# A change to a kernel

A Trainium2 kernel in raw Bass. Each change is traced through the code before it is run; then its result is given, and at the end why.

## The inputs

From the reference program:

~~~python
D_MODEL = 2048
BATCH = 1
SEQ = 256
DEPTH = 1
DEC_BATCH = 8
DEC_SEQ = 8
PAST_LEN = 2048
PAGE_SIZE = 128
CONV_W = D_MODEL // 4
NSA_W = D_MODEL // 2
MLSTM_W = D_MODEL // 4
MIX_W = CONV_W + NSA_W + MLSTM_W
CONV_K = 3
HEAD_DIM = 64
NSA_HEADS = NSA_W // HEAD_DIM
NSA_KV_HEADS = 4
NSA_GROUP = NSA_HEADS // NSA_KV_HEADS
CMP_STRIDE = 16
CMP_BLOCK = 2 * CMP_STRIDE
SEL_BLOCK = 64
SEL_TOPN = 16
WINDOW = 512
SEL_QBLOCK = 64
WIN_QBLOCK = 128
MLSTM_HEADS = 4
MLSTM_DH = MLSTM_W // MLSTM_HEADS
MLSTM_CHUNK = 64
PEER_HEADS = 8
PEER_NKEYS = 128
PEER_EXPERTS = PEER_NKEYS * PEER_NKEYS
PEER_DKEY = 256
PEER_TOPK = 16
PEER_TBLOCK = 128
RMS_EPS = 1e-6
MASK_BIG = 1e9
SPLIT_SIZES = (CONV_W, CONV_W, CONV_W, NSA_W, 6 * NSA_KV_HEADS * HEAD_DIM, 3 * NSA_HEADS,
               MLSTM_W, MLSTM_W, MLSTM_W, MLSTM_W, MLSTM_HEADS, MLSTM_HEADS)
IN_COLS = sum(SPLIT_SIZES)
kernel_name = 'hymba_conv_nsa_mlstm_peer_step'
~~~

The reference program's inputs, by name, type and shape:

~~~text
x_prompt: float32 [1, 256, 2048]
x_sample: float32 [8, 8, 2048]
cache_nsa_kv: float32 [1, 160, 128, 4, 4, 64]
state_win_kv: float32 [1, 8, 512, 2, 4, 64]
state_conv: float32 [1, 8, 2, 512]
state_mlstm_C: float32 [1, 8, 4, 128, 128]
state_mlstm_n: float32 [1, 8, 4, 128]
state_mlstm_m: float32 [1, 8, 4]
page_table: int32 [8, 16]
norm1_g: float32 [1, 2048]
w_in: float32 [1, 2048, 6200]
conv_w: float32 [1, 3, 512]
mlstm_gate_b: float32 [1, 2, 4]
mlstm_norm_g: float32 [1, 512]
w_out: float32 [1, 2048, 2048]
norm2_g: float32 [1, 2048]
peer_wq: float32 [1, 2048, 2048]
peer_subkeys: float32 [1, 8, 2, 128, 128]
peer_u: float32 [1, 16384, 2048]
peer_v: float32 [1, 16384, 2048]
final_norm_g: float32 [2048]
~~~

## The kernel

This version passes the check below. Parts that the changes do not touch are left out, as marked.

~~~python
from contextlib import ExitStack
import numpy as np
import concourse.bass as bass
from concourse import mybir
F32 = mybir.dt.float32
I32 = mybir.dt.int32
BF16 = mybir.dt.bfloat16
U32 = mybir.dt.uint32
ALU = mybir.AluOpType
ACT = mybir.ActivationFunctionType
AX = mybir.AxisListType.X
P = 128
D = 2048
SEQ, DEC_B, DEC_S = 256, 8, 8
# ... lines 15 to 19 left out
WIN = 512
# ... lines 21 to 33 left out
ZC = 6200
TILES = 3
ROWS = [128, 128, 64]
KT = D // P
# ... lines 38 to 41 left out
KS = KT // NSLOT
# ... lines 43 to 66 left out
    before = [slot[:p].count(b) for p, b in enumerate(slot)]
# ... lines 68 to 115 left out
def bc(ap, shape):
    return ap.to_broadcast(shape)
def hybrid_step(nc, at, ncol, const, x_prompt, x_sample, cache_nsa_kv, state_win_kv, state_conv, state_mlstm_C,
                state_mlstm_n, state_mlstm_m, page_table, norm1_g, w_in, conv_w, mlstm_gate_b, mlstm_norm_g,
                w_out, norm2_g, peer_wq, peer_subkeys, peer_u, peer_v, final_norm_g,
                y_prompt, y_sample, p_rows, p_win, p_conv, p_C, p_n, p_m,
                s_rows, s_win, s_conv, s_C, s_n, s_m,
                new_kv, conv_ext, branch_out, x1_rows, z_rows):
    with ExitStack() as ctx:
        def sem(name):
            return ctx.enter_context(nc.semaphore(name))
# ... lines 127 to 132 left out
        R_X = R_PROD + D // 2
        R_XT = R_X + D
        R_Y = R_XT + D
        R_SKT = R_Y + D
        R_RING = R_SKT + D
        R_Z = R_RING + NSLOT * KS * WC
# ... lines 139 to 147 left out
        X, XT, Y = mem(R_X, D), mem3(R_XT, KT, P), mem(R_Y, D)
        QP = mem3(R_Y, 16, P)
        RING = mem(R_RING, NSLOT * KS * WC).rearrange("p (s k n) -> p s k n", s=NSLOT, k=KS)
        TAILW = mem3(R_RING, KT, TAIL)
        Z = [mem(R_Z, ZC), mem(R_Z + ZC, ZC), mem(R_Z, ZC)]
        G2B = [z[:, 0:D] for z in Z]
        XS, XTS = mem(R_Z + ZC, D), mem3(R_X + 1024, KT, 64)
# ... lines 155 to 160 left out
        ACC = [mem(R_ACC, D), mem(R_Z + ZC, D), X]
# ... lines 162 to 218 left out
            return small(a * b).rearrange("p (a b) -> p a b", a=a)
        G1T, G2T, GB = small(KT), small(KT), small(8)
        ss, rstd = small(4), small(4)
        WAITED = small(1)
        GATE = small(48)
        PT_ROW = small(128).bitcast(I32)
        smx, ssum, srec = small(4), small(4), small(4)
        blk, blkw, blkb, top8 = small(33), small(33), small(33), small(8)
        pmx, psm, pfac = small3(2, 4), small3(2, 4), small3(2, 4)
        cmx, csm = small(16), small(16)
        ILOG, FLOG, BCUM, GLOG, MMAX, MT1, MT2, MLAST, MNEW, WL, SSQ, BM = (small3(TILES, MH) for _ in range(12))
        M0, M0B, DEN, EX, QN = small(MH), small(MH), small(2), small(2), small(8)
        DECD, DECB = small3(MH, DEC_B), small3(MH, DEC_B)
        NT, NO = small(32), small(36)
        EIDX, GG = small3(TILES, EXPERTS).bitcast(I32), small3(TILES, EXPERTS)
        DOTS = small(EXPERTS)
# ... lines 235 to 241 stand in the diff
        ld_xs, a_zs, st_z, ld_z = sem("sample_x_in"), sem("sample_z_staged"), sem("sample_z_stored"), sem("sample_z_in")
        st_kv, st_out = sem("new_kv_stored"), sem("outputs_stored")
        t_qk, v_qk = sem("qk_transposed"), sem("qkt_stored")
        pages_in, pv_in, win_in, vnew_in = sem("pages_in"), sem("page_values_in"), sem("window_in"), sem("new_values_in")
        v_qb, t_cmp, a_cmp, t_kt, a_kt = sem("qb_ready"), sem("cmp_kv_done"), sem("cmp_kv_stored"), sem("keys_transposed"), sem("keys_stored")
        t_wins, t_small, t_sel = sem("win_scores_done"), sem("cmp_new_scores_done"), sem("sel_scores_done")
        v_winm, v_cmpm, v_selm = sem("win_masked"), sem("cmp_max_ready"), sem("sel_masked")
        a_p, v_pc, t_imp = sem("sample_exp_done"), sem("cmp_probs_ready"), sem("importance_done")
        t_pt, a_pt, t_pv, v_or = sem("probs_transposed"), sem("probs_t_stored"), sem("values_done"), sem("branch_rows_ready")
        st_or, ld_os, a_gate = sem("branch_rows_stored"), sem("branch_rows_in"), sem("gate_exp_done")
        v_crep, t_pc, v_pck, t_pcs, v_pcm, a_pce = (sem("compress_repeated"), sem("pcmp_kv_done"), sem("pcmp_kv_stored"),
                                                    sem("pcmp_scores_done"), sem("pcmp_masked"), sem("pcmp_exp_done"))
        v_pcp, t_pct, v_pct, t_pcv, v_pcy = sem("pcmp_probs_ready"), sem("pcmp_transposed"), sem("pcmp_t_stored"), sem("pcmp_values_done"), sem("pcmp_y_ready")
        t_us, v_um, a_ue, t_ut, a_ut, t_uv, v_uy = (sem("unit_scores_done"), sem("unit_masked"), sem("unit_exp_done"),
                                                    sem("unit_transposed"), sem("unit_t_stored"), sem("unit_values_done"), sem("unit_y_ready"))
# ... lines 257 to 269 left out
        ld_g2, ld_gf, ld_sk, t_sk, v_sk, a_qp, t_sc, a_sc = (
            sem("norm2_g_in"), sem("final_g_in"), sem("subkeys_in"), sem("subkeys_transposed"), sem("subkeys_t_stored"),
            sem("peer_q_stored"), sem("key_scores_done"), sem("key_scores_stored"))
        v_cd, a_cd, v_route, v_acc0 = sem("candidates_shifted"), sem("gates_exp"), sem("routes_ready"), sem("peer_sum_starts")
# ... lines 274 to 286 left out
        rows = lambda t: slice(0, ROWS[t])
# ... lines 288 to 304 left out
        def sample_nsa(pe):
            ident, comp = k_("ident"), k_("compress")
            pe.sem_inc(t_pv, 7)
            with pe.Fori(0, DEC_B) as b:
# ... lines 309 to 352 left out
                def turn(n):
                    bank = 4 + n % 2
                    if n == 0:
                        last = nc.tensor.transpose(ps[:, bank, 0:128], PC, ident)
                    elif n == 1:
                        pe.wait_ge(a_p, b * 3 + 2)
                        for w in range(4):
                            last = nc.tensor.transpose(ps[:, bank, w * 128:w * 128 + 128], SW[:, w * 128:w * 128 + 128], ident)
                    elif n == 2:
                        pe.wait_ge(a_p, b * 3 + 3)
                        nc.tensor.transpose(ps[0:8, bank, 0:128], SW[:, 512:520], ident)
                        last = nc.tensor.transpose(ps[0:8, bank, 128:256], SS[:, 2048:2056], ident)
                    else:
                        for q in range(4):
                            o = (n - 3) * 512 + q * 128
                            last = nc.tensor.transpose(ps[:, bank, q * 128:q * 128 + 128], SS[:, o:o + 128], ident)
# ... lines 369 to 445 left out
                pe.wait_ge(a_ut, UT0[t] + (t + 1) * (n + 1))
                if n >= 2:
                    pe.wait_ge(v_uy, NU * t + n - 1)
                for g in range(GRP):
                    for kt in range(t + 1):
                        o = ZKV + 512 * br + 256 + kv * 64
                        last = nc.tensor.matmul(ps[:, 6 + n % 2, g * 64:g * 64 + 64], PPT[:, kt, g * P:g * P + P],
                                                Z[kt][:, o:o + 64], start=(kt == 0), stop=(kt == t))
                last.then_inc(t_uv, 1)
        @block.sync
        def _(sp):
            sp.dma_start(KONST, const).then_inc(ld_const, 16)
            sp.dma_start(GB, mlstm_gate_b.rearrange("a b h -> a (b h)").to_broadcast([P, 8])).then_inc(ld_small, 16)
            sp.dma_start(PT_ROW[0:1, :], page_table.rearrange("(a b) g -> a (b g)", a=1)).then_inc(ld_pt, 16)
            x_rows = [x_prompt[0, 0:P], x_prompt[0, P:SEQ], x_sample.rearrange("b s d -> (b s) d")]
            ext_rows = [conv_ext[0:258], conv_ext[0:258], conv_ext[258:338].rearrange("(b s) n -> b s n", s=10)]
# ... lines 462 to 490 stand in the diff
                kv = Z[t][r, ZKV:ZKV + 1536]
                if t < 2:
                    q = slice(P * t, P * t + P)
                    sp.dma_start(p_rows[0, 0, q].rearrange("p a h d -> p (a h d)"), kv[:, 0:1024]).then_inc(st_out, 16)
                    sp.dma_start(p_win[0, 0, q].rearrange("p a h d -> p (a h d)"), kv[:, 1024:1536]).then_inc(st_out, 16)
                else:
                    sp.dma_start(new_kv, kv).then_inc(st_kv, 16)
                    sp.dma_start(s_rows[0].rearrange("b s a h d -> (b s) (a h d)"), kv[:, 0:1024]).then_inc(st_out, 16)
                    def pages(b, part, done, which=range(NPAGE)):
                        for g in which:
                            page = sp.value_load(PT_ROW[0:1, bass.ds(b * NPAGE + g, 1)], min_val=0, max_val=cache_nsa_kv.shape[1] - 1)
                            sp.dma_start(PAGES[g][:, part], cache_nsa_kv[0].rearrange("g p a h d -> g p (a h d)")[bass.ds(page, 1)]
                                         .rearrange("g p n -> (g p) n")[:, part]).then_inc(done, 16)
                    def window(b):
                        for w in range(4):
                            sp.dma_start(WINP[w], state_win_kv[0].rearrange("b (w p) a h d -> b w p (a h d)", p=P)[bass.ds(b, 1), w]
# ... lines 507 to 548 left out
                if t < 2:
                    sp.dma_start(ext[2 + P * t:2 + P * t + P], u).then_inc(st_u, 16)
                    sp.wait_ge(st_u, 32 + 16 * t)
                    if t == 1:
                        sp.dma_start(p_conv[0, 0], ext[256:258]).then_inc(st_out, 16)
                    for j, o in ((0, ZQ + 512), (1, CH)):
                        sp.dma_start(Z[t][:, o:o + 512], ext[P * t + j:P * t + j + P]).then_inc(ld_u, 16)
                else:
# ... lines 557 to 559 left out
                    sp.dma_start(s_conv[0], ext[:, 8:10]).then_inc(st_out, 16)
# ... lines 561 to 568 left out
                if t == 1:
# ... lines 570 to 573 left out
                    sp.dma_start(p_n[0, 0], N32[32:36]).then_inc(st_out, 16)
                    sp.dma_start(p_m[0], MNEW[0:1, 1]).then_inc(st_out, 16)
                if t == 2:
                    sp.wait_ge(st_or, 48 * DEC_B + 48)
                    for n in range(3):
                        sp.dma_start(OS[n][0:64], branch_out[n].rearrange("b q h d -> (b q) (h d)")).then_inc(ld_os, 16)
                    sp.dma_start(MC[3], state_mlstm_C[0].rearrange("b h d e -> h d b e")[3]).then_inc(ld_mc, 16)
                    out_weights(4, 12)
                    for h in range(MH):
                        sp.wait_ge(v_c, MH + h + 1)
                        sp.dma_start(s_C[0].rearrange("b h d e -> h d b e")[h], MC[h]).then_inc(st_c, 16)
                    sp.wait_ge(v_no, 2)
                    sp.dma_start(s_n[0].rearrange("b h d -> (b h) d"), N32[0:32]).then_inc(st_out, 16)
                    for b in range(DEC_B):
                        sp.dma_start(s_m[0, b:b + 1], MNEW[8 * b:8 * b + 1, 2]).then_inc(st_out, 16)
                sp.wait_ge(v_y, t + 1)
                if t == 2:
                    sp.wait_ge(st_c, 16 * 2 * MH)
                sp.dma_start(X[r], x_rows[t]).then_inc(ld_xr, 16)
# ... lines 593 to 604 stand in the diff
                    sp.wait_ge(v_x1, 8)
                    sp.dma_start(x1_rows[0], X).then_inc(st_x1, 16)
            sp.wait_ge(st_c, 16 * 2 * MH)
            sp.dma_start(ACC[1], x1_rows[0]).then_inc(ld_x1, 16)
            sp.dma_start(GFB, final_norm_g.rearrange("(a n) -> a n", a=1).to_broadcast([P, D])).then_inc(ld_gf, 16)
            for t in range(TILES):
                sp.wait_ge(v_out, t + 1)
                out = y_prompt[0, P * t:P * t + P] if t < 2 else y_sample.rearrange("b s d -> (b s) d")
                sp.dma_start(out, ACC[t][rows(t)]).then_inc(st_out, 16)
            sp.wait_ge(st_out, 16 * 23)
        @block.tensor
        def _(pe):
            ident, ones, comp = k_("ident"), k_("ones"), k_("compress")
            pe.wait_ge(ld_const, 16)
            def transposed(t, src, done, bank=0):
                r = ROWS[t]
                for j in range(4):
                    for q in range(4):
                        k = 4 * j + q
                        last = nc.tensor.transpose(ps[:, bank + j, q * P:q * P + r], src[0:r, k * P:(k + 1) * P], ident[0:r, 0:r])
                    last.then_inc(done, 1)
            stepped = [0]
            def row_step(bank=0):
                x = stepped[0]
                p = ON_PE[x]
                pe.wait_ge(g_in[SLOT[p]], 16 * BEFORE[p] + 16)
                pe.wait_ge(a_diag, x + 1)
                for j in range(4):
                    last = nc.tensor.matmul(ps[:, bank + j, :], DIAG[:, x % NDIAG], BUF[SLOT[p]][:, j * WC:j * WC + WC],
                                            start=(x in PE_AT), stop=(x + 1 in PE_AT))
                last.then_inc(p_used, 1)
                stepped[0] += 1
# ... lines 637 to 651 stand in the diff
                            pe.wait_ge(a_z, 13 * t + i + 1)
                            if t:
                                pe.wait_ge(a_zs, i + 1)
                        elif t == 0:
                            banks = (2 + i % 2,)
                            pe.wait_ge(a_z, 4 + max(i - 1, Z_FIRST))
                        else:
                            banks = (2, 3)
                            pe.wait_ge(a_z, 13 + 4 + i)
                            pe.wait_ge(a_zs, 4 + i)
                        if i < NFULL:
                            pe.wait_ge(w_slot[s], 4 * W0[t] + 16 * i + 16)
                        else:
                            pe.wait_ge(w_tail, 16 * t + 16)
                        steps = range(KS * s, KS * s + KS) if i < NFULL else range(KT)
                        weights = lambda k: RING[:, s, k - KS * s, :] if i < NFULL else TAILW[:, k, :]
                        n = WC if i < NFULL else TAIL
                        for k in steps:
                            last = nc.tensor.matmul(ps[:, banks[0], 0:n], XT[:, k, :], weights(k), start=(k == 0), stop=(k == KT - 1))
                        for k in steps if t else ():
                            for x in range(2):
                                last = nc.tensor.matmul(ps[64 * x:64 * x + 64, banks[1], 0:n // 2], XTS[:, k, :], weights(k)[:, x * (n // 2):(x + 1) * (n // 2)],
                                                        start=(k == 0), stop=(k == KT - 1))
                        last.then_inc(w_used if i < NFULL else z_done, 1)
                    filled = [0]
                    def fill():
                        z_part(Z_FIRST + filled[0] // NSLOT, filled[0] % NSLOT)
                        filled[0] += 1
                    for i in range(Z_FIRST):
                        for s in range(NSLOT):
                            z_part(i, s)
# ... lines 683 to 688 stand in the diff
                    last = nc.tensor.transpose(ps[:, Q_BANKS[t][n // 4], (n % 4) * P:(n % 4) * P + r], z[0:r, o:o + P], ident[0:r, 0:r])
                    if n % 4 == 3:
                        last.then_inc(t_qk, 1)
                def mlstm_qk():
                    for n, o in ((0, ZMQ), (1, ZMK)):
                        for h in range(MH):
                            last = nc.tensor.transpose(ps[:, 6 + n, h * P:h * P + r], z[0:r, o + h * P:o + h * P + P], ident[0:r, 0:r])
                        last.then_inc(t_mt, 1)
                if t < 2:
                    fill()
                pe.wait_ge(v_qk, 9 * t + 9)
                if t == 2:
                    pe.wait_ge(v_flush, 1)
                    sample_nsa(pe)
                else:
                    prompt_nsa(pe, t, fill)
# ... lines 705 to 723 left out
                def out_part(n):
# ... lines 725 to 727 left out
                    for j in range(KS):
                        last = nc.tensor.matmul(ps[0:r, 4 + c, :], XT[:, KS * Y_ORDER[i] + j, 0:r], RING[:, c, j, :],
# ... lines 730 to 748 left out
                for h in range(MH):
                    hh = MH * t + h
                    vals = [Z[u][0:ROWS[u], ZMV + h * P:ZMV + h * P + P] for u in tiles]
# ... lines 752 to 829 left out
                def pair_scores(c):
                    pe.wait_ge(a_qp, 4 * t + c + 1)
                    if c >= 2:
                        pe.wait_ge(a_sc, 4 * t + c - 1)
# ... lines 834 to 836 left out
                def query_transposed(c):
                    pe.wait_ge(a_q2, c + 1)
                    if c >= 2:
                        pe.wait_ge(a_sc, 4 * t + c - 1)
# ... lines 841 to 843 left out
                if t == 2:
                    for c in range(4):
                        if c >= 2:
                            pe.wait_ge(a_q2, c - 1)
                        for s in range(NSLOT):
# ... lines 849 to 851 left out
                            for k in range(KS):
                                last = nc.tensor.matmul(ps[0:64, 4 + c % 2, :], XT[:, KS * s + k, 0:64], RING[:, s, k, :],
# ... lines 854 to 866 left out
                for c in range(4):
                    if c >= 2:
                        pe.wait_ge(a_qp, 4 * t + c - 1)
                    for s in range(NSLOT):
# ... lines 871 to 873 left out
                        for j in range(4):
                            for k in range(KS):
                                last = nc.tensor.matmul(ps[:, 4 + c % 2, j * P:j * P + r], RING[:, s, k, j * P:j * P + P], XT[:, KS * s + k, 0:r],
# ... lines 877 to 886 left out
        def _(act):
            act.sem_inc(a_z, 4)
            act.sem_inc(a_zs, 4)
            def gelu_exp(t):
                act.wait_ge(v_ge, t + 1)
                nc.scalar.activation(GE1[:, 0:COLS[t]], GE1[:, 0:COLS[t]], ACT.Exp, scale=-GELU_C).then_inc(a_ge, 1)
            def first_square(u):
                act.wait_ge(ld_x, 16 * u + 16) if u < 2 else act.wait_ge(ld_xs, 16)
                if u:
                    act.wait_ge(a_own, u + 1)
                nc.scalar.activation(XSQ[rows(u)], (X, X, XS)[u][rows(u)], ACT.Square, accum_out=ss[rows(u), N1[u]]).then_inc(a_own, 1)
            def first_root(u):
                act.wait_ge(v_rstd1, R1[u])
                nc.scalar.activation(rstd[rows(u), N1[u]], ss[rows(u), N1[u]], ACT.Sqrt).then_inc(a_own, 1)
            def first_scale(u):
                x = (X, X, XS)[u][rows(u)]
                act.wait_ge(v_rstd1, R2[u])
                nc.scalar.activation(x, x, ACT.Copy, scale=rstd[rows(u), N1[u]]).then_inc(a_xn, 1)
                act.wait_ge(a_xn, u + 1)
            diags = [0]
            def weight_diags(n):
                for x in range(diags[0], diags[0] + n):
# ... lines 909 to 911 left out
                    nc.scalar.activation(DIAG[:, x % NDIAG], k_("ident"), ACT.Copy, scale=GG[:, 0, c:c + 1]).then_inc(a_diag, 1)
                diags[0] += n
            for t in range(TILES):
                m, r, z = ROWS[t], rows(t), Z[t]
                if t == 0:
                    first_square(0)
                    first_root(0)
                    first_scale(0)
# ... lines 920 to 938 left out
                nc.scalar.activation(GATE[r], z[r, ZG:ZG + 48], ACT.Exp, scale=-1.0).then_inc(a_gate, 1)
                def out_gate():
                    nc.scalar.activation(z[r, ZMO:ZMO + 512], z[r, ZMO:ZMO + 512], ACT.Exp, scale=-1.0).then_inc(a_sig, 1)
                def mlstm_qk():
                    if t == 1:
                        act.wait_ge(st_z, 32 * 13)
                    for bank, out in ((6, MQT[:, :, 0:m]), (7, MKT[:, :, P * (t % 2):P * (t % 2) + m])):
                        act.wait_ge(t_mt, 2 * t + 1 + bank // 7)
                        nc.scalar.copy(out, ps[:, bank].rearrange("p (h n) -> p h n", h=MH)[:, :, 0:m]).then_inc(a_mt, 1)
                if t < 2:
                    act.wait_ge(v_pcm, t + 1)
                    nc.scalar.activation(PCM, PCM, ACT.Exp, scale=SCALE).then_inc(a_pce, 1)
                    z_out(Z_FIRST)
                    def unit_exp(n):
                        act.wait_ge(v_um, NU * t + n + 1)
                        for g in range(GRP):
                            row = PP[:, n % 2, g, 0:(t + 1) * P]
                            nc.scalar.activation(row, row, ACT.Exp, bias=pmx[:, n % 2, g:g + 1], scale=SCALE,
# ... lines 957 to 974 left out
                else:
                    out_gate()
                    with act.Fori(0, DEC_B // 2) as bb:
                        for x in range(2):
# ... lines 979 to 983 left out
                            def keys(g):
# ... lines 985 to 989 left out
                                bank = (4, 2)[g % 2]
                                nc.scalar.copy((KTG, PTB)[g % 2], ps[:, bank:bank + 2, :]).then_inc(a_kt, 1)
# ... lines 992 to 1003 left out
                            nc.scalar.activation(PC[:, 0:127], PC[:, 0:127], ACT.Exp, bias=smx[:, 0:1], scale=SCALE,
# ... lines 1005 to 1007 left out
                            nc.scalar.activation(SW, SW, ACT.Exp, bias=smx[:, 2:3], scale=SCALE, accum_out=ssum[:, 2:3]).then_inc(a_p, 1)
# ... lines 1009 to 1013 left out
                            nc.scalar.activation(SS, SS, ACT.Exp, bias=smx[:, 1:2], scale=SCALE, accum_out=ssum[:, 1:2]).then_inc(a_p, 1)
# ... lines 1015 to 1018 left out
                def yt_stored(i):
                    j = Y_ORDER[i]
                    act.wait_ge(t_y, 4 * t + i + 1)
                    nc.scalar.copy(XT[:, 4 * j:4 * j + 4, 0:m], ps[:, y_bank(t, i)].rearrange("p (q n) -> p q n", q=4)[:, :, 0:m]).then_inc(a_yt, 1)
# ... lines 1023 to 1026 left out
                nc.scalar.activation(MT2[r, t], MT2[r, t], ACT.Exp, scale=-1.0).then_inc(a_mf, 1)
# ... lines 1028 to 1042 left out
                    nc.scalar.activation(WL[:, 0:2], WL[:, 0:2], ACT.Exp).then_inc(a_wl, 1)
                if t == 2:
                    act.wait_ge(v_wl, 3)
                    nc.scalar.activation(WL[r, 2], WL[r, 2], ACT.Exp).then_inc(a_wl, 1)
                    nc.scalar.activation(MT1[r, 2], MT1[r, 2], ACT.Exp).then_inc(a_wl, 1)
                act.wait_ge(v_ssq, t + 1)
                nc.scalar.activation(SSQ[r, t], SSQ[r, t], ACT.Sqrt).then_inc(a_ssq, 1)
                for i in range(2, 4):
                    yt_stored(i)
                act.wait_ge(v_x1, 4 * t + 4)
                nc.scalar.activation(Y[r], X[r], ACT.Square, accum_out=ss[r, 1:2]).then_inc(a_ss2, 1)
                act.wait_ge(v_ss2, 2 * t + 1)
                nc.scalar.activation(rstd[r, 1:2], ss[r, 1:2], ACT.Sqrt).then_inc(a_ss2, 1)
                act.wait_ge(v_ss2, 2 * t + 2)
                nc.scalar.activation(H[t][r], X[r], ACT.Copy, scale=rstd[r, 1:2]).then_inc(a_h, 1)
                for k in range(KT):
                    if k % 4 == 0:
                        act.wait_ge(t_h, 4 * t + k // 4 + 1)
                    nc.scalar.activation(XT[:, k, 0:m], ps[:, k // 4, (k % 4) * P:(k % 4) * P + m], ACT.Copy, scale=G2T[:, k:k + 1]).then_inc(a_ht, 1)
                def scores_out(c):
                    act.wait_ge(t_sc, 4 * t + c + 1)
                    if c >= 2:
                        act.wait_ge(v_route, 4 * t + c - 1)
                    nc.scalar.copy(SC[c % 2][r], ps[r, 6 + c % 2].rearrange("p (q n) -> p q n", q=4)).then_inc(a_sc, 1)
                for c in range(4):
                    act.wait_ge(w_used, W1[t] + 16 + 4 * c + 4)
                    if t == 2:
                        if c >= 2:
                            act.wait_ge(t_q2, c - 1)
                        nc.scalar.copy(QTOK[0:64, c % 2], ps[0:64, 4 + c % 2, :]).then_inc(a_q2, 1)
                        act.wait_ge(t_q2, c + 1)
                    bank = 6 + c % 2 if t == 2 else 4 + c % 2
                    nc.scalar.copy(QP[:, 4 * c:4 * c + 4, 0:m], ps[:, bank].rearrange("p (j n) -> p j n", j=4)[:, :, 0:m]).then_inc(a_qp, 1)
                    if t and c < 3:
                        weight_diags(PE_PLAN[c + 1])
                    elif t:
                        weight_diags(NDIAG)
                    if t == 2:
# ... lines 1081 to 1092 stand in the diff
                    weight_diags(PE_PLAN[4] - NDIAG)
# ... lines 1094 to 1099 stand in the diff
            for t in range(TILES):
                r = rows(t)
                act.wait_ge(v_x2, t + 1)
                nc.scalar.activation(JUNK[t % 2][r], ACC[t][r], ACT.Square, accum_out=ss[r, t:t + 1]).then_inc(a_ss3, 1)
                act.wait_ge(v_ss3, t + 1)
                nc.scalar.activation(rstd[r, t:t + 1], ss[r, t:t + 1], ACT.Sqrt).then_inc(a_ss3, 1)
        @block.vector
        def _(dve):
            cnt = Counts(dve)
            taken = [0]
            def own(ins, plain=False):
                cnt.own(ins, v_own)
                if plain:
                    nc.vector.memset(WAITED, 0.0)
            def take(n):
                for p in ON_DVE[taken[0]:taken[0] + n]:
# ... lines 1116 to 1118 left out
                    if kind == "u":
                        nc.vector.tensor_tensor_reduce(out=PROD, in0=rows_in, in1=H[t], scale=1.0, scalar=0.0, op0=ALU.mult,
# ... lines 1121 to 1144 left out
            def add_tensor_sums(group, bank):
                dve.wait_ge(p_used, PE_AT[group + 1])
                for j in range(4):
                    a = ACC[0][:, j * WC:j * WC + WC]
                    own(nc.vector.tensor_tensor(a, a, ps[:, bank + j], ALU.add))
# ... lines 1150 to 1160 left out
            def first_mean(u):
                dve.wait_ge(a_own, R1[u])
                nc.vector.tensor_scalar(ss[rows(u), N1[u]], ss[rows(u), N1[u]], 1.0 / D, EPS, ALU.mult, ALU.add).then_inc(v_rstd1, 1)
            def first_rstd(u):
                dve.wait_ge(a_own, R2[u])
                nc.vector.reciprocal(rstd[rows(u), N1[u]], rstd[rows(u), N1[u]]).then_inc(v_rstd1, 1)
            def besides_head(t, h):
                r, z = rows(t), Z[t]
# ... lines 1169 to 1198 left out
            def route_pair(t, c):
                m, r, sets, hs = ROWS[t], rows(t), slice(4 * c, 4 * c + 4), slice(2 * c, 2 * c + 2)
# ... lines 1201 to 1205 left out
                own(nc.vector.tensor_tensor(CAND[r].rearrange("p h (i j) -> p h i j", i=TOPK), bc(tv(0).unsqueeze(3), [m, 2, TOPK, TOPK]),
                                            bc(tv(1).unsqueeze(2), [m, 2, TOPK, TOPK]), ALU.add))
# ... lines 1208 to 1212 left out
                for x, rank, num in ((0, FHI, E1), (1, FLO, E2)):
                    oh, ohf = OH[r].rearrange("p (h k i) -> p h k i", h=2, k=TOPK), OH[r].rearrange("p (x i) -> p x i", i=TOPK)
                    own(nc.vector.tensor_tensor(ohf, bc(k_("iota16")[r].unsqueeze(1), [m, 32, TOPK]),
                                                bc(flat(rank).unsqueeze(2), [m, 32, TOPK]), ALU.is_equal))
                    own(nc.vector.tensor_tensor(oh, oh, bc(ti(x).unsqueeze(2), [m, 2, TOPK, TOPK]), ALU.mult))
                    own(nc.vector.reduce_sum(flat(num), ohf, AX))
                if t < 2:
                    nc.vector.scalar_tensor_tensor(out=EIDX[r, t, 32 * c:32 * c + 32], in0=flat(E1), scalar=float(NKEY), in1=flat(E2),
                                                   op0=ALU.mult, op1=ALU.add).then_inc(v_route, 1)
                else:
                    for odd in range(2):
                        o = (64 * odd + 16 * c, 64 * odd + 16 * c + 16)
                        own(nc.vector.scalar_tensor_tensor(out=EIDX[r, 2, o[0]:o[1]], in0=E1[r, 2 * c + odd], scalar=float(NKEY),
                                                           in1=E2[r, 2 * c + odd], op0=ALU.mult, op1=ALU.add))
                    nc.vector.tensor_copy(EIDX[64:P, 2, 16 * c:16 * c + 16], EIDX[r, 2, o[0]:o[1]]).then_inc(v_route, 1)
                dve.wait_ge(v_route, 4 * t + c + 1)
            dve.wait_ge(ld_const, 16)
            own(nc.vector.memset(NO, 0.0))
            for t in range(TILES):
                m, r, z = ROWS[t], rows(t), Z[t]
                if t == 0:
# ... lines 1234 to 1245 stand in the diff
                        dve.wait_ge(w_used, W0[1] + max(i - 2, 0))
                        take(3 if i % 3 else 2)
                    paced_at[0] += n
                paced(NSLOT * Z_FIRST)
                if t == 2:
                    dve.wait_ge(st_x1, 16)
                qt = QTS if t == 2 else QT
                for bank in range(2):
                    dve.wait_ge(t_qk, 3 * t + bank + 1)
                    for e in range(2):
                        for x in range(2):
                            nc.vector.tensor_copy(qt[64 * e:64 * e + 64, 4 * bank:4 * bank + 4].rearrange("p (m x) n -> p x m n", x=2)[:, x, :, 0:m],
                                                  ps[64 * x:64 * x + 64, Q_BANKS[t][bank]].rearrange("p (e m n) -> p e m n", e=2, m=2)[:, e, :, 0:m]
                                                  ).then_inc(v_qk, 1)
                dve.wait_ge(t_qk, 3 * t + 3)
                if t < 2:
# ... lines 1262 to 1279 left out
                if t < 2:
                    paced()
                    for u in range(t + 1):
                        nc.vector.tensor_copy(CREP[:, u].rearrange("p (h c) -> p h c", c=16),
                                              bc(k_("compress")[:, 120 - 8 * u:136 - 8 * u].unsqueeze(1), [P, 8, 16])).then_inc(v_crep, 1)
                    dve.wait_ge(t_pc, t + 1)
                    nc.vector.tensor_copy(KC.rearrange("p a b -> p (a b)"), ps[:, 5, 0:32]).then_inc(v_pck, 1)
                    for o in range(2):
                        for v in range(2):
                            nc.vector.tensor_tensor(VBD[:, o, 256 * v:256 * v + 256].rearrange("p (g d) -> p g d", g=GRP),
                                                    bc(ps[:, 6, (2 * o + v) * 64:(2 * o + v) * 64 + 64].unsqueeze(1), [P, GRP, HD]),
                                                    bc(k_("headmask")[:, 4 * v:4 * v + 4].unsqueeze(2), [P, GRP, HD]), ALU.mult).then_inc(v_pck, 1)
# ... lines 1292 to 1294 left out
                    for e in range(2):
                        own(nc.vector.tensor_tensor(PCM.rearrange("p (k e g c) -> p e k g c", e=2, k=2, g=GRP)[:, e],
                                                    ps[:, 0 if e else 7, 0:128].rearrange("p (k g c) -> p k g c", k=2, g=GRP),
                                                    bc(k_("cmpneg%d" % t).unsqueeze(1).unsqueeze(1), [P, 2, GRP, 16]), ALU.add))
                    own(nc.vector.reduce_max(cmx, s3, AX))
                    nc.vector.tensor_tensor(s3, s3, bc(cmx.unsqueeze(2), [P, HEADS, 16]), ALU.subtract).then_inc(v_pcm, 1)
                    paced()
                    dve.wait_ge(a_pce, t + 1)
                    nc.vector.tensor_tensor(s3, s3, bc(k_("cmpone%d" % t).unsqueeze(1), [P, HEADS, 16]), ALU.mult).then_inc(v_pcp, 1)
# ... lines 1304 to 1312 left out
                    for o in range(2):
                        dve.wait_ge(t_pcv, 2 * t + o + 1)
                        nc.vector.tensor_tensor(Y[:, YB + o * 512:YB + o * 512 + 512].rearrange("p (h d) -> p h d", d=HD),
                                                ps[:, 6 + o].rearrange("p (h d) -> p h d", d=HD),
                                                bc(csm[:, 8 * o:8 * o + 8].unsqueeze(2), [P, 8, HD]), ALU.mult).then_inc(v_pcy, 1)
                    def unit_mask(n):
# ... lines 1319 to 1324 left out
                        own(nc.vector.tensor_tensor(PP[:, n % 2, :, t * P:t * P + P], src[:, :, t * P:t * P + P],
                                                    bc(k_("causal").unsqueeze(1), [P, GRP, P]), ALU.add))
# ... lines 1327 to 1331 left out
                    for n, (br, kv) in enumerate(UNITS):
# ... lines 1333 to 1339 left out
                        own(nc.vector.tensor_tensor(OTMP.rearrange("p (g d) -> p g d", g=GRP),
                                                    ps[:, 6 + n % 2, 0:256].rearrange("p (g d) -> p g d", g=GRP),
                                                    bc(pfac[:, n % 2].unsqueeze(2), [P, GRP, HD]), ALU.mult))
# ... lines 1343 to 1350 left out
                else:
# ... lines 1352 to 1355 left out
                    for b in range(DEC_B):
# ... lines 1357 to 1387 left out
                        for g in range(4):
                            dve.wait_ge(t_sel, 4 * b + g + 1)
                            own(nc.vector.tensor_tensor(SS[:, g * 512:g * 512 + 512].rearrange("p (n k) -> p n k", k=64),
                                                        ps[:, g].rearrange("p (n k) -> p n k", k=64),
                                                        bc(blkb[:, 8 * g:8 * g + 8].unsqueeze(2), [P, 8, 64]), ALU.add))
# ... lines 1393 to 1422 left out
                for h in range(MH):
# ... lines 1424 to 1451 left out
                    if t == 2:
                        bm = k_("batchmask")
                        own(nc.vector.tensor_tensor(QCM[r], ps[r, m_memory:m_memory + 2, :].rearrange("p j (b e) -> p (j b) e", e=DH),
                                                    bc(bm[r].unsqueeze(2), [m, DEC_B, DH]), ALU.mult))
# ... lines 1456 to 1466 left out
                    own(nc.vector.tensor_tensor_reduce(out=HN[r], in0=yh, in1=yh, scale=1.0, scalar=0.0, op0=ALU.mult, op1=ALU.add,
# ... lines 1468 to 1471 left out
                    if t == 2 and h == 0:
                        dve.wait_ge(ld_os, 48)
                        for n in range(3):
                            o = OS[n][r].rearrange("p (h d) -> p h d", d=HD)
                            own(nc.vector.tensor_tensor(o, o, bc(gate[:, n].unsqueeze(2), [m, HEADS, HD]), ALU.mult))
# ... lines 1477 to 1485 left out
                if t == 1:
                    nc.vector.tensor_tensor(WL[:, 0:2], GLOG[:, 0:2], bc(MLAST[:, 1:2], [P, 2, MH]), ALU.subtract).then_inc(v_wl, 1)
# ... lines 1488 to 1496 left out
                for h in range(MH if t else 0):
# ... lines 1498 to 1508 left out
                    else:
                        nc.vector.tensor_scalar(KW[r, 0], z[r, ZMK + h * DH:ZMK + h * DH + DH], WL[r, 2, h:h + 1], DH ** -0.5, ALU.mult, ALU.mult)
                        nc.vector.tensor_tensor(VB[r], bc(z[r, ZMV + h * DH:ZMV + h * DH + DH].unsqueeze(1), [m, DEC_B, DH]),
                                                bc(k_("batchmask")[r].unsqueeze(2), [m, DEC_B, DH]), ALU.mult).then_inc(v_kw, 1)
                        dve.wait_ge(ld_mc, 16 * MH)
                        own(nc.vector.tensor_tensor(MC[h], MC[h], bc(DECB[:, h].unsqueeze(2), [P, DEC_B, DH]), ALU.mult))
# ... lines 1515 to 1531 left out
                own(nc.vector.tensor_tensor(y, y, bc(SSQ[r, t].unsqueeze(2), [m, MH, DH]), ALU.mult))
                dve.sem_inc(v_y, 1)
                dve.wait_ge(ld_xr, 16 * t + 16)
                for c in range(4):
                    if t:
                        take(5)
                    dve.wait_ge(w_used, W1[t] + 12 + c + 1)
                    x = X[r, c * WC:c * WC + WC]
                    nc.vector.tensor_tensor(x, x, ps[r, 4 + c, :], ALU.add).then_inc(v_x1, 1)
                if t == 0:
                    for j in range(4):
                        dve.wait_ge(t_sk, j + 1)
                        nc.vector.tensor_copy(SKT[:, 4 * j:4 * j + 4], ps[:, j].rearrange("p (q n) -> p q n", q=4)).then_inc(v_sk, 1)
                dve.wait_ge(a_ss2, 2 * t + 1)
                nc.vector.tensor_scalar(ss[r, 1:2], ss[r, 1:2], 1.0 / D, EPS, ALU.mult, ALU.add).then_inc(v_ss2, 1)
                dve.wait_ge(a_ss2, 2 * t + 2)
                nc.vector.reciprocal(rstd[r, 1:2], rstd[r, 1:2]).then_inc(v_ss2, 1)
                dve.wait_ge(t_h, 4 * t + 4)
                dve.wait_ge(ld_g2, 16 * t + 16)
                own(nc.vector.tensor_tensor(H[t][r], H[t][r], G2B[t][r], ALU.mult))
                if t == 0:
                    nc.vector.tensor_copy(ACC[0], X).then_inc(v_acc0, 1)
                    dve.wait_ge(v_acc0, 1)
                if t == 2:
                    own(nc.vector.tensor_copy(H[2][64:P], H[2][r]))
                for c in range(4):
                    if t:
                        take(10 if c == 0 else 0)
                    if t == 2 and c == 0:
# ... lines 1561 to 1570 stand in the diff
                nc.vector.tensor_tensor(g, CVAL[r], bc(CVAL[r, :, 0:1], [m, PH, TOPK]), ALU.subtract).then_inc(v_cd, 1)
                dve.wait_ge(a_cd, t + 1)
                own(nc.vector.reduce_sum(GSUM[r], g, AX))
                own(nc.vector.reciprocal(GSUM[r], GSUM[r]))
                if t < 2:
                    own(nc.vector.tensor_tensor(g, g, bc(GSUM[r].unsqueeze(2), [m, PH, TOPK]), ALU.mult))
                else:
                    own(nc.vector.tensor_tensor(CVAL[r], g, bc(GSUM[r].unsqueeze(2), [m, PH, TOPK]), ALU.mult))
                    for odd in range(2):
                        own(nc.vector.tensor_copy(GG[64 * odd:64 * odd + 64, 2, 0:64].rearrange("p (c k) -> p c k", k=TOPK),
                                                  CVAL[r].rearrange("p (c x) k -> p x c k", x=2)[:, odd]))
                    own(nc.vector.memset(X[64:P], 0.0))
            def final_norm(t):
                x2, c, r = ACC[t][rows(t)], slice(t, t + 1), rows(t)
                dve.wait_ge(a_ss3, 2 * t + 1)
                nc.vector.tensor_scalar(ss[r, c], ss[r, c], 1.0 / D, EPS, ALU.mult, ALU.add).then_inc(v_ss3, 1)
                if t < 2:
                    take(2)
# ... lines 1589 to 1605 left out
            own(nc.vector.tensor_copy(HALF[rows(2)], X[64:P]))
            nc.vector.tensor_tensor(X[rows(2)], X[rows(2)], HALF[rows(2)], ALU.add).then_inc(v_x2, 1)
            final_norm(2)
        @block.gpsimd
        def _(pool):
            tables = {"u": peer_u[0], "v": peer_v[0], "p": peer_v[0]}
            for p, (kind, t, c) in enumerate(ORDER):
# ... lines 1613 to 1615 left out
                if SLOT[p] >= NBUF and q is None:
                    pool.wait_ge(w_used, W1[2] + W_REST)
                if q is not None:
# ... lines 1619 to 1621 left out
_INS = ["x_prompt", "x_sample", "cache_nsa_kv", "state_win_kv", "state_conv", "state_mlstm_C", "state_mlstm_n",
        "state_mlstm_m", "page_table", "norm1_g", "w_in", "conv_w", "mlstm_gate_b", "mlstm_norm_g", "w_out", "norm2_g",
        "peer_wq", "peer_subkeys", "peer_u", "peer_v", "final_norm_g"]
_OUTS = [("y_prompt", (1, 256, 2048)), ("y_sample", (8, 8, 2048)), ("p_rows", (1, 1, 256, 4, 4, 64)),
         ("p_win", (1, 1, 256, 2, 4, 64)), ("p_conv", (1, 1, 2, 512)), ("p_C", (1, 1, 4, 128, 128)), ("p_n", (1, 1, 4, 128)),
         ("p_m", (1, 1, 4)), ("s_rows", (1, 8, 8, 4, 4, 64)), ("s_win", (1, 8, 512, 2, 4, 64)), ("s_conv", (1, 8, 2, 512)),
# ... lines 1628 to 1646 left out
~~~

## The check

Each version is built for the chip and then run in the instruction-level simulator with its race detector on. The run must end, and the outputs must be finite and agree with the reference within bounds. A version can fail by a data race, a semaphore race, a deadlock, NaN or inf, wrong values, a read of memory that it has not written, or a refusal by the build. The simulator fills memory that was never written with NaN and refuses most reads of bytes that still belong to an earlier tile.

## Change 1, to the kernel above

~~~diff
--- before.py
+++ after.py
@@ -235,7 +235,7 @@
         ps = ctx.enter_context(nc.psum_tensor("ps", [P, 8, 512], F32))
         ld_const, ld_x, ld_small, ld_pt = sem("ld_const"), sem("x_in"), sem("ld_small"), sem("ld_page_table")
         v_own, a_own, a_xn = sem("vector_step_done"), sem("x_ss_or_root"), sem("x_scaled")
-        v_rstd1, t_x, v_xt = sem("rstd1_ready"), sem("x_transposed"), sem("xt_stored")
+        v_rstd1, t_x, v_xt, a_xt = sem("rstd1_ready"), sem("x_transposed"), sem("xt_stored"), sem("second_xt_stored")
         w_slot = [sem("w_slot%d_in" % s) for s in range(NSLOT)]
         w_used, w_tail = sem("w_slot_used"), sem("w_tail_in")
         z_done, a_z = sem("z_product_done"), sem("z_stored")
@@ -462,29 +462,26 @@
             for t in range(TILES):
                 r = rows(t)
                 if t < 2:
-                    if t:
-                        sp.wait_ge(v_acc0, 1)
-                    sp.dma_start(X[r], x_rows[t]).then_inc(ld_x, 16)
-                    if t:
-                        sp.dma_start(XS[rows(2)], x_rows[2]).then_inc(ld_xs, 16)
-                        sp.wait_ge(v_cd, 1)
-                    else:
+                    if t == 0:
+                        sp.dma_start(X, x_rows[0]).then_inc(ld_x, 16)
                         with nc.allow_non_contiguous_dma(reason="vectors laid along partitions"):
                             sp.dma_start(G1T, norm1_g[0].rearrange("(k p) -> p k", p=P)).then_inc(ld_small, 16)
                             sp.dma_start(G2T, norm2_g[0].rearrange("(k p) -> p k", p=P)).then_inc(ld_small, 16)
                     for i in range(NFULL):
                         for s in range(NSLOT):
-                            if i:
+                            if t or i:
                                 sp.wait_ge(w_used, W0[t] + i * NSLOT + s - 3)
                             sp.dma_start(RING[:, s], w_part(w_in, Z_ORDER[i], s)).then_inc(w_slot[s], 16)
                     sp.wait_ge(w_used, W0[t] + 4 * NFULL - 3)
                     sp.dma_start(TAILW, w_in[0].rearrange("(k p) n -> p k n", p=P)[:, :, NFULL * WC:]).then_inc(w_tail, 16)
                     if t == 0:
                         sp.dma_start(SK, peer_subkeys[0].rearrange("h c n d -> n (h c) d")).then_inc(ld_sk, 16)
+                        sp.dma_start(s_win[0].rearrange("b w a h d -> b w (a h d)")[:, 0:WIN - 8],
+                                     state_win_kv[0].rearrange("b w a h d -> b w (a h d)")[:, 8:WIN]).then_inc(st_out, 16)
                     sp.wait_ge(a_z, 13 * t + 17)
                 else:
                     sp.wait_ge(v_c, MH)
-                    sp.wait_ge(st_out, 16 * 7)
+                    sp.wait_ge(st_out, 16 * 8)
                     sp.wait_ge(st_z, 32 * 13)
                     sp.dma_start(Z[2][r], z_rows).then_inc(ld_z, 16)
                     sp.wait_ge(ld_z, 16)
@@ -593,12 +590,14 @@
                 sp.dma_start(G2B[t], norm2_g.to_broadcast([P, D])).then_inc(ld_g2, 16)
                 for w, n0 in ((w_out, 0), (peer_wq, 16)):
                     for n in range(12 if w is w_out else 0, 16):
+                        if t == 0 and w is peer_wq and n == 8:
+                            sp.wait_ge(v_acc0, 1)
+                            sp.dma_start(X, x_rows[1]).then_inc(ld_x, 16)
+                            sp.dma_start(XS[rows(2)], x_rows[2]).then_inc(ld_xs, 16)
                         sp.wait_ge(w_used, W1[t] + n0 + n - 3)
                         part = w_part(w, n % 4, Y_ORDER[n // 4]) if w is w_out else w_part(w, n // 4, n % 4)
                         sp.dma_start(RING[:, n % 4], part).then_inc(w_slot[n % 4], 16)
                 if t == 2:
-                    sp.dma_start(s_win[0].rearrange("b w a h d -> b w (a h d)")[:, 0:WIN - 8],
-                                 state_win_kv[0].rearrange("b w a h d -> b w (a h d)")[:, 8:WIN]).then_inc(st_out, 16)
                     sp.dma_start(s_win[0].rearrange("b w a h d -> b w (a h d)")[:, WIN - 8:WIN],
                                  new_kv.rearrange("(b s) n -> b s n", s=8)[:, :, 1024:1536]).then_inc(st_out, 16)
                 if t == 1:
@@ -637,15 +636,16 @@
             for t in range(TILES):
                 r = ROWS[t]
                 z = Z[t]
-                if t:
-                    pe.wait_ge(a_sc, 4 * t)
                 if t < 2:
                     pe.wait_ge(a_xn, t + 1)
                     transposed(t, X, t_x)
                     if t:
                         pe.wait_ge(a_xn, 3)
+                        pe.wait_ge(a_sc, 4)
                         transposed(2, XS, t_x, 4)
-                    pe.wait_ge(v_xt, (4, 12)[t])
+                        pe.wait_ge(a_xt, 32)
+                    else:
+                        pe.wait_ge(v_xt, 4)
                     def z_part(i, s):
                         if i < Z_FIRST:
                             banks = (4 + i % 4, i % 4)
@@ -683,6 +683,7 @@
                     fill()
                     pe.wait_ge(a_z, 13 * t + 4 + Z_FIRST)
                 else:
+                    pe.wait_ge(a_sc, 4 * t)
                     pe.wait_ge(ld_z, 16)
                 for n in range(12):
                     o = ZQ + P * n if n < 8 else ZKV + 512 * (1 + (n - 8) // 2) + P * (n % 2)
@@ -1081,12 +1082,12 @@
                         scores_out(c)
                     elif c:
                         scores_out(c - 1)
-                    if t == 0 and c == 2:
+                    if t == 0 and c == 1:
                         first_square(1)
                         first_square(2)
-                if t == 0:
-                    first_root(1)
-                    first_root(2)
+                    if t == 0 and c == 2:
+                        first_root(1)
+                        first_root(2)
                 if t < 2:
                     scores_out(3)
                 if t:
@@ -1094,6 +1095,12 @@
                 if t == 0:
                     first_scale(1)
                     first_scale(2)
+                    for u, xt, bank in ((1, XT, 0), (2, XTS, 4)):
+                        n = ROWS[u]
+                        for k in range(KT):
+                            if k % 4 == 0:
+                                act.wait_ge(t_x, 4 * u + k // 4 + 1)
+                            nc.scalar.activation(xt[:, k, 0:n], ps[:, bank + k // 4, (k % 4) * P:(k % 4) * P + n], ACT.Copy, scale=G1T[:, k:k + 1]).then_inc(a_xt, 1)
                 act.wait_ge(v_cd, t + 1)
                 nc.scalar.activation(GG[r, t], GG[r, t], ACT.Exp).then_inc(a_cd, 1)
             gelu_exp(2)
@@ -1234,12 +1241,10 @@
                     first_mean(0)
                     first_rstd(0)
                     dve.wait_ge(ld_small, 48)
-                for u, xt, bank in ([(0, XT, 0)], [(1, XT, 0), (2, XTS, 4)], [])[t]:
-                    n = ROWS[u]
-                    for j in range(4):
-                        dve.wait_ge(t_x, 4 * u + j + 1)
-                        nc.vector.tensor_tensor(xt[:, 4 * j:4 * j + 4, 0:n], ps[:, bank + j].rearrange("p (q n) -> p q n", q=4)[:, :, 0:n],
-                                                bc(G1T[:, 4 * j:4 * j + 4].unsqueeze(2), [P, 4, n]), ALU.mult).then_inc(v_xt, 1)
+                for j in range(4 if t == 0 else 0):
+                    dve.wait_ge(t_x, j + 1)
+                    nc.vector.tensor_tensor(XT[:, 4 * j:4 * j + 4], ps[:, j].rearrange("p (q n) -> p q n", q=4),
+                                            bc(G1T[:, 4 * j:4 * j + 4].unsqueeze(2), [P, 4, P]), ALU.mult).then_inc(v_xt, 1)
                 paced_at = [0]
                 def paced(n=1):
                     for i in range(paced_at[0], paced_at[0] + n if t == 1 else 0):
@@ -1561,10 +1566,10 @@
                         dve.wait_ge(st_c, 16 * 2 * MH)
                     dve.wait_ge(a_sc, 4 * t + c + 1)
                     route_pair(t, c)
-                    if t == 0 and c == 1:
+                    if t == 0 and c == 0:
                         first_mean(1)
                         first_mean(2)
-                    if t == 0 and c == 2:
+                    if t == 0 and c == 1:
                         first_rstd(1)
                         first_rstd(2)
                 g = GG[r, t].rearrange("p (h k) -> p h k", h=PH)
~~~

### Trace

1. Hunks in diff order.
 - New semaphore `a_xt`.
 - SP: the loads of `X` (rows 1) and `XS` move from the top of t=1 to t=0, `peer_wq` part n=8. `sp.wait_ge(v_cd, 1)` goes. Ring loads at t=1, i=0 gain a `w_used` wait. The large `s_win` DRAM copy moves to t=0, and the `st_out` wait goes from 7 to 8 times 16.
 - PE: `a_sc` 4*t leaves the top of the loop. It sits before the `XS` transposes (t=1) and before `ld_z` (t=2). The wait on `v_xt` 12 becomes `a_xt` 32.
 - ACT: squares move from c=2 to c=1, roots from after the loop to c=2. 32 `ACT.Copy` instructions from PSUM banks 0-7 write `XT` and `XTS`.
 - DVE: the t=1 stores of `XT`/`XTS` go. Means move to c=0, reciprocals to c=1.

2. Can the early load of `X` overwrite tile 0? It follows `sp.wait_ge(v_acc0, 1)`. DVE increments `v_acc0` on `tensor_copy(ACC[0], X)`, after waiting `a_ss2` and `t_h` 4. The transposes of H follow the ACT instruction that reads X and writes H. The Square, the Copy and the DVE read of X are therefore complete. The old load carried the same `v_acc0` wait, now issued explicitly at the new point.

3. `XS` is `mem(R_Z + ZC, D)`, the first 2048 columns of `Z[1]`. At t=0 the printed z and norm gain traffic uses `Z[0]`. `ACC[1]` is loaded there only at the end and `G2B[1]` at t=1. None of these accesses meets the earlier load at t=0.

4. Does SP hang at n=8? It has already queued `peer_wq` parts 0-7. The DVE path to `v_acc0` needs w_out products, `t_sk` and `t_h`, none of which needs part 8. After `v_acc0`, SP issues X and XS, then resumes ring loads. Closed by the position of `v_acc0` before `route_pair(0, 0)`.

5. Ring loads without `v_cd`. For t=1, i=0, slot s the wait is `W0[1] + s - 3`. The products before `W0[1]` are the 32 of w_out and peer_wq. The last user of slot s is product number W0[1]-4+s counted from zero, so a count of W0[1]+s-3 is exactly its completion. Slots 0..3 give -3,-2,-1,0. This agrees with the i>0 formula. The PE waits `4*W0[t]+16*i+16` on each slot are unchanged, and each slot still has one DMA in flight. Could routing scratch share ring bytes? Route pair 0 already runs while SP refills the ring for later `peer_wq` parts under `w_used` alone, so the printed structure leaves no use for `v_cd` there. The scratch map itself is left out.

6. `st_out`: t=0 gives `p_rows`, `p_win`; t=1 gives those two plus `p_conv`, `p_n`, `p_m`. That is 7, and the moved copy makes 8. The wait at t=2 asks 128, the exact total then issued. The final total of 23 does not change, since one copy only moved. The copy writes rows 0..503 of `s_win`, and the other writes 504..511, so they are disjoint.

7. ACT/DVE interleaving at t=0. ACT c=1: copy QP, `scores_out(0)`, squares 1 and 2. DVE: `route_pair(0,0)` after `a_sc` 1, then means. ACT c=2: copy QP, `scores_out(1)`, then roots, which need the means. DVE: `route_pair(0,1)` after `a_sc` 2, then reciprocals, which need the roots. ACT c=3: `scores_out(2)` needs `v_route` 1; the last needs `v_route` 2. Does any edge turn back? The reciprocals wait for roots that follow `scores_out(1)`, already issued; the roots wait for means that follow pair 0 only. No cycle. The order of `a_own` increments (two squares, then two roots) and of `v_rstd1` (two means, then two reciprocals) is as before, so `R1` and `R2` keep their meaning.

8. Squares at c=1 wait `ld_x` 32. Does SP need ACT to get there? It needs `w_used` up to part 7 and `v_acc0`. PE parts 0-7 are query groups c=0,1, which need no ACT copy of c=1, because among the query products only those of c>=2 wait `a_qp`. No hang. `XSQ`'s address is left out; its old use at c=2 already overlapped live `XT` and `QP`.

9. End of t=0: ACT scales X and XS, giving `a_xn` 2 and 3. PE then transposes X into banks 0-3. Are those banks free without `a_sc` 4? They last held H's transposes, read by ACT into `XT`, and ACT's `a_qp` and scaling instructions come later in its queue. Waiting `a_xn` 2 covers them. The DVE `SKT` reads precede `v_acc0`, which precedes the load of X and hence the scaling.

10. Banks 4-7 held query products and scores. PE waits `a_sc` 4 before the `XS` transposes, and the last `scores_out` follows all `a_qp` copies on ACT. ACT reads bank k//4 after `t_x` 5..8, and 4+k//4 after 9..12. The bank is complete when `last.then_inc` fires, so no PE write meets an ACT read in one bank.

11. `XT` overwrite: all tile 0 query products were awaited by ACT at c=3 (`w_used` W1[0]+32). `XTS` starts at `R_X + 1024` and so covers the upper half of X. Its first write waits `t_x` 9, after the X transposes in PE program order; the Trainium skill's TensorE page says matmuls complete in that order. X is dead then. Shapes: 16*64 = 1024 columns, source slice q*128..+64, the same as the transpose output.

12. `G1T` on ACT: DVE waited `ld_small` 48 before storing the first `XT`, and ACT is downstream through PE. The operand form matches the `G2T` copy already used, and ScalarE may read PSUM and write SBUF. The t=1 z products wait `a_xt` 32 = 16+16, covering every read of banks 0-7 as well as the writes of `XT`/`XTS`.

13. ACT waits `v_cd` only after the copies. DVE reaches `v_cd` without needing `a_xt`, and PE's transposes do not need `a_cd`; no cycle. DVE's tail (`GSUM`, gate product) may now overlap PE's z work. ACT's z stores still follow `v_cd`, and the tail touches `GG` and `GSUM` only. `GG` is a `small` buffer; `GSUM`'s place is left out.

14. At t=2 `a_sc` 8 still precedes `ld_z` and the first PSUM write. Any other reader of `v_xt` beyond 4 lies in omitted lines; none is printed.

15. No fault follows from the printed lines. The riskiest new access is ACT's `XTS` store over X, closed by `act.wait_ge(t_x, 4 * u + k // 4 + 1)` with u=2; next is the reuse of banks 4-7, closed by `pe.wait_ge(a_sc, 4)`. The remaining risk is the unprinted aliasing of routing scratch once the `v_cd` and `v_xt` ordering is gone. The forecast is a pass.

Verdict before the run: it passes the check (chance of passing: 83 in 100).

### Result

The version passed the check.

## Why change 1 passed

A near version deadlocked:

~~~text
DeadlockException: Deadlock detected!
simulate(): machine quiescent with 33 timeline(s) still parked — deadlock:
  core 0 I-10756: parked on SemWait { wait: SyncWait { sync_type: semaphore, id: 231, ant_name: Some("routes_ready"), wait_mode: sem_ge_imm, wait_value: Some(1), wait_reg: None }, receive_overhead_ns: 8 }
  core 0 I-222: parked on SemWait { wait: SyncWait { sync_type: semaphore, id: 115, ant_name: Some("w_slot_used"), wait_mode: sem_ge_imm, wait_value: Some(73), wait_reg: None }, receive_overhead_ns: 0 }
[cut]
~~~

From that version to this one (the hunks that bear on the fault; one other is left out):

~~~diff
--- before.py
+++ after.py
@@ -463,10 +463,6 @@
                 r = rows(t)
                 if t < 2:
-                    if t:
-                        sp.wait_ge(v_acc0, 1)
-                    sp.dma_start(X[r], x_rows[t]).then_inc(ld_x, 16)
-                    if t:
-                        sp.dma_start(XS[rows(2)], x_rows[2]).then_inc(ld_xs, 16)
-                    else:
+                    if t == 0:
+                        sp.dma_start(X, x_rows[0]).then_inc(ld_x, 16)
                         with nc.allow_non_contiguous_dma(reason="vectors laid along partitions"):
                             sp.dma_start(G1T, norm1_g[0].rearrange("(k p) -> p k", p=P)).then_inc(ld_small, 16)
@@ -595,4 +591,8 @@
                 for w, n0 in ((w_out, 0), (peer_wq, 16)):
                     for n in range(12 if w is w_out else 0, 16):
+                        if t == 0 and w is peer_wq and n == 8:
+                            sp.wait_ge(v_acc0, 1)
+                            sp.dma_start(X, x_rows[1]).then_inc(ld_x, 16)
+                            sp.dma_start(XS[rows(2)], x_rows[2]).then_inc(ld_xs, 16)
                         sp.wait_ge(w_used, W1[t] + n0 + n - 3)
                         part = w_part(w, n % 4, Y_ORDER[n // 4]) if w is w_out else w_part(w, n // 4, n % 4)
@@ -1061,11 +1061,4 @@
                         act.wait_ge(t_h, 4 * t + k // 4 + 1)
                     nc.scalar.activation(XT[:, k, 0:m], ps[:, k // 4, (k % 4) * P:(k % 4) * P + m], ACT.Copy, scale=G2T[:, k:k + 1]).then_inc(a_ht, 1)
-                if t == 0:
-                    first_square(1)
-                    first_square(2)
-                    first_root(1)
-                    first_root(2)
-                    first_scale(1)
-                    first_scale(2)
                 def scores_out(c):
                     act.wait_ge(t_sc, 4 * t + c + 1)
@@ -1090,4 +1083,10 @@
                     elif c:
                         scores_out(c - 1)
+                    if t == 0 and c == 1:
+                        first_square(1)
+                        first_square(2)
+                    if t == 0 and c == 2:
+                        first_root(1)
+                        first_root(2)
                 if t < 2:
                     scores_out(3)
@@ -1557,8 +1558,4 @@
                     nc.vector.tensor_copy(ACC[0], X).then_inc(v_acc0, 1)
                     dve.wait_ge(v_acc0, 1)
-                    first_mean(1)
-                    first_mean(2)
-                    first_rstd(1)
-                    first_rstd(2)
                 if t == 2:
                     own(nc.vector.tensor_copy(H[2][64:P], H[2][r]))
@@ -1570,4 +1567,10 @@
                     dve.wait_ge(a_sc, 4 * t + c + 1)
                     route_pair(t, c)
+                    if t == 0 and c == 0:
+                        first_mean(1)
+                        first_mean(2)
+                    if t == 0 and c == 1:
+                        first_rstd(1)
+                        first_rstd(2)
                 g = GG[r, t].rearrange("p (h k) -> p h k", h=PH)
                 nc.vector.tensor_tensor(g, CVAL[r], bc(CVAL[r, :, 0:1], [m, PH, TOPK]), ALU.subtract).then_inc(v_cd, 1)
~~~

The risky place is where ACT's `first_square(1)` sits relative to SP's reload of `X`. In the near version SP issued that reload at the top of t=1, behind all of tile 0's `peer_wq` parts. ACT's squares stood before its first QP copy.

`first_square(1)` waits `ld_x` 32. PE's third query group waits `a_qp` 1, which ACT had not reached. SP's refill for part n waits `W1[0] + 16 + n - 3`. With `W1[0]` = 48 (12 full column blocks of 4 parts, inferred because its definition is left out), n=12 gives exactly the 73 in the message. Two query groups supply only 72. SP therefore never reached the load, and the ring closed. DVE's means, placed before `route_pair(0, 0)`, waited for those squares, which fits the parked wait on `routes_ready` 1.

Here the load stands at `w is peer_wq and n == 8`, after `sp.wait_ge(v_acc0, 1)`. Tile 0 reaches `v_acc0` without part 8. The squares follow the copies for c=0 and c=1, so `a_qp` is already 2. The means follow pair 0 and the reciprocals pair 1, matching the roots after `scores_out(1)`. The deciding rule comes from the code: a wait holds everything later on its queue, so no chain of waits may return to its own queue behind it.

On a chip. No chip run of this version is shown, and a pass in the simulator leaves that open.

The trace in hindsight. The forecast was right. Steps 4, 7 and 8 decided it: parts 0-7 need no QP copy by ACT, `v_acc0` precedes part 8, and means, roots and reciprocals alternate without a back edge. Recounted: `st_out` 7+1=8 and 23 in all, `a_xt` 16+16=32, refill thresholds -3 to 0, `t_x` 5..8 and 9..12.

The run settles for the simulator the doubts left on unprinted addresses: routing scratch against the ring in step 5, `XSQ` in step 8, `GSUM` in step 13, and other `v_xt` readers in step 14. Those parts rested on left-out lines. Step 8 also leaned on the old c=2 placement for `XSQ`. The trace did not form the number 73, but it tested the same edges.

To carry over. When a prefetch and its first consumer move among ring refills, list what the loading queue must pass before the load, and check that none of it needs a signal the consumer's engine gives only after waiting for that load.
